# A change to a kernel

A Trainium2 kernel in Tile. Each change is traced through the code before it is run; then its result is given, and at the end why.

## The inputs

From the reference program:

~~~python
D_MODEL = 1024
BATCH = 1
SEQ = 1024
DEPTH = 2
N_A_LAYERS = DEPTH // 2
N_B_LAYERS = DEPTH - N_A_LAYERS
SSM_WIDTH = D_MODEL
GROUP = 16
N_GROUPS = SSM_WIDTH // GROUP
STATE = 64
DT_MIN = 1e-3
DT_MAX = 1e-1
N_HEADS = 16
HEAD_DIM = D_MODEL // N_HEADS
ATTN_WIDTH = N_HEADS * HEAD_DIM
Q_BLOCK = 128
EPS = 1e-6
GRID_W = 64
CTX_LEN = 256
NORM_EPS = 1e-6
ROPE_BASE = 10000.0
NEG_INF = -1e30
A_HEADS = 8
A_KV_HEADS = 2
A_HEAD_DIM = 64
WINDOW = 128
A_BLOCK = 128
B_WIDTH = 512
B_GROUPS = 4
B_CHUNK = 128
C_HEADS = 8
C_Q_LORA = 384
C_KV_LORA = 256
C_NOPE = 64
C_ROPE = 32
C_V = 64
C_BLOCK = 128
D_WIDTH = 512
D_CONV = 3
N_EXPERTS = 16
EXPERT_FF = 1024
EC_FACTOR = 2
A_Q_W = A_HEADS * A_HEAD_DIM
A_KV_W = A_KV_HEADS * A_HEAD_DIM
EVEN_CTX_COLS = 2 * A_KV_W
EVEN_IN = EVEN_CTX_COLS + A_Q_W + 2 * B_WIDTH
EVEN_OUT = A_Q_W + B_WIDTH
ODD_CTX_COLS = C_KV_LORA + C_ROPE
ODD_IN = ODD_CTX_COLS + C_Q_LORA + 3 * D_WIDTH
ODD_OUT = C_HEADS * C_V + D_WIDTH
N_ODD = DEPTH // 2
def setup_inputs(seed=0):
    out = dict(first_inputs(seed))
    for name, value in second_inputs(seed + 1).items():
        if name != "x":
            out[name + "_2"] = value
    return out
def setup_inputs(seed=0):
    import zlib
    import numpy as np
    out = dict(_drawn_inputs(seed))
    spreads = {}
    factors = {'a_norm_g': 8.0,
     'a_mod_b': 6.313,
     'a_A_re': 8.0,
     'a_b_glu': 8.0,
     'kv_norm_g': 8.0,
     'kv_mod_b': 8.0,
     'k_norm_g': 8.0,
     'b_norm_g': 8.0,
     'b_mod_b': 5.692,
     'q_norm_g': 8.0,
     'ctx_2': 3.312,
     'mod_b_2': 3.663,
     'norm2_g_2': 3.68,
     'ev_sink_2': 64.0,
     'ev_sgu_norm_g_2': 22.418,
     'ev_sgu_b_2': 11.843,
     'od_q_norm_g_2': 8.0,
     'od_w_uq_2': 3.658,
     'od_kv_norm_g_2': 8.0,
     'od_conv_w_2': 3.23}
    for name, (base, spread) in spreads.items():
        noise = np.random.default_rng([zlib.crc32(name.encode()), seed]).standard_normal(out[name].shape)
        drawn = base * np.exp(spread * noise) if base else spread * noise
        out[name] = jnp.asarray(drawn.astype(out[name].dtype))
    for name, factor in factors.items():
        out[name] = (out[name] * factor).astype(out[name].dtype)
    return out
~~~

## The kernel

This version passes the check below. Parts that the changes do not touch are left out, as marked.

~~~python
import math
from contextlib import ExitStack
import numpy as np
import concourse.bass as bass
import concourse.tile as tile
from concourse import mybir
F32 = mybir.dt.float32
F32R = mybir.dt.float32r
BF16 = mybir.dt.bfloat16
I32 = mybir.dt.int32
U32 = mybir.dt.uint32
AF = mybir.ActivationFunctionType
OP = mybir.AluOpType
AX = mybir.AxisListType
PSUM = bass.MemoryType.PSUM
DRAM = bass.MemoryType.DRAM
P = 128
D = 1024
KT = D // P
SEQ = 1024
NT = SEQ // P
CTX = 256
NCT = CTX // P
EPS = 1e-6
NEG = -1e30
GROUPS = 64
PAIRS = 32
STEP = 8
CHUNKS = SEQ // STEP
HEADS = 16
HD = 64
NEXP = 16
# ... lines 33 to 39 stand in the diff
    i = np.arange(P)
    cst[:, CI_ID:CI_ID + P] = np.eye(P, dtype=f)
    cst[:, CI_REV:CI_REV + P] = np.eye(P, dtype=f)[:, ::-1]
    caus = np.where(i[None, :] <= i[:, None], f(0), f(NEG))
    prev = np.where(i[None, :] >= i[:, None], f(0), f(NEG))
# ... lines 45 to 50 stand in the diff
        n = rot // 4
        inv = f(10000.0) ** (-np.arange(n, dtype=f) / f(n))
        ang = np.concatenate([row[:, None] * inv, col[:, None] * inv], -1).astype(f)
        c, s = np.cos(ang).astype(f), np.sin(ang).astype(f)
        return np.stack([np.concatenate([c, c], -1), np.concatenate([-s, s], -1)], 0)
    return {"k_cst": cst, "k_caus": caus, "k_prev": prev,
            "k_rope64": rope(64), "k_rope32": rope(32)}
class Act:
    def __init__(self, pool, n, nk=KT, name="a", bufs=2):
        self.pool, self.n, self.nk, self.name, self.bufs = pool, n, nk, name, bufs
        self.hi, self.lo = {}, {}
    def group(self, g):
        if g not in self.hi:
            w = min(512, self.n - g * 512)
            bufs = self.bufs if w == 512 else 1
            for part, tag in ((self.hi, "h"), (self.lo, "l")):
                part[g] = self.pool.tile([P, self.nk, w], F32R, name=f"{self.name}{tag}{w}", bufs=bufs)
        return self.hi[g], self.lo[g]
    def span(self, k, m, cnt):
        hi, lo = self.group(m // 4)
        c = slice(m % 4 * P, (m % 4 + cnt) * P)
        return hi[:, k, c], lo[:, k, c]
class ActK:
    def __init__(self, pool, n):
# ... lines 75 to 81 left out
class Sink:
    def __init__(self, pool, bufs, then):
        self.pool, self.bufs, self.then = pool, bufs, then
    def pair(self):
        return self.pool.tile([P, 2, D], F32, name="xin", bufs=self.bufs)
class Net:
    def __init__(self, ctx, tc, a, out):
        self.ctx, self.tc, self.nc, self.a, self.out = ctx, tc, tc.nc, a, out
        self.cp = self.pool("cst", 1)
        self.sm = self.pool("sm", 2)
# ... lines 92 to 119 left out
    def pool(self, name, bufs, space=None, ctx=None, side=None):
# ... lines 121 to 126 left out
    def load_consts(self):
        nc, cp = self.nc, self.cp
        self.cst = cp.tile([P, CI_END], F32, name="cst")
        nc.sync.dma_start(self.cst, self.a["k_cst"])
        self.id = self.cst[:, CI_ID:CI_ID + P]
        self.rev = self.cst[:, CI_REV:CI_REV + P]
        self.pick = self.cst[:, CI_PICK:CI_PICK + 1]
        self.idb = cp.tile([P, P], BF16, name="idb")
        self.nc.vector.tensor_copy(self.idb, self.id)
# ... lines 136 to 151 left out
    def columns(self, specs, name):
        nc = self.nc
        rows = sum(s[1].shape[0] for s in specs)
        src = self.col_source()
        at, r = {}, 0
        for key, ap in specs:
            k, w = ap.shape
# ... lines 159 to 161 left out
        ps = self.psC.tile([P, 512], F32, name="pC")
        nc.tensor.transpose(ps[:, :rows], src[:rows, :], self.id[:rows, :rows])
# ... lines 164 to 166 left out
    def rstd(self, ssq, n, width, name="rstd", bufs=2):
        nc = self.nc
        v = self.sm.tile([P, 16], F32, name="rs_v")
        nc.vector.tensor_scalar(v[:, :n], ssq, 1.0 / width, EPS, op0=OP.mult, op1=OP.add)
        r = self.sm.tile([P, 16], F32, name=name, bufs=bufs)
        nc.gpsimd.tensor_tensor(r[:, :n], v[:, :n], self.mhalf[:, :n], OP.pow)
        return r[:, :n]
    def load_w(self, W, c0, n):
        return [t for k in range(0, W.shape[0] // P, 2) for t in self.load_w2(W, k, c0, n)]
    def load_w2(self, W, k, c0, n):
        nc = self.nc
        kk = min(2, W.shape[0] // P - k)
# ... lines 179 to 182 left out
        nc.scalar.activation(hi[:, :kk, :n], raw[:, :kk, :n], AF.Copy)
# ... lines 184 to 187 left out
        mm(ps, lhsT=lh, rhs=rh, start=first, stop=False)
        mm(ps, lhsT=lh, rhs=rl, start=False, stop=False)
        return mm(ps, lhsT=ll, rhs=rh, start=False, stop=last)
# ... lines 191 to 215 left out
    def split(self, hi, lo, src):
        self.nc.scalar.activation(hi, src, AF.Copy)
        self.nc.vector.tensor_tensor(lo, src, hi.bitcast(F32), OP.subtract)
    def rms(self, tiles):
        n = len(tiles)
        ssq = self.sm.tile([P, 4], F32, name="ssq")
        for j in range(n):
            junk = self.sm.tile([P, D], BF16, name="junk", bufs=1)
            self.nc.scalar.activation(junk, tiles[j], AF.Square, accum_out=ssq[:, j:j + 1])
        return self.rstd(ssq[:, :n], n, D)
    def norm_steps(self, pool, pair, gs, sh, hT, m0):
        nc = self.nc
        rows = []
        def scale():
            t = pair() if callable(pair) else pair
# ... lines 231 to 234 left out
        def turn(k):
            ps = self.psT.tile([P, 512], F32, name="pT").rearrange("p (i c) -> p i c", i=2)
            h = pool.tile([P, 2, 2 * P], F32, name="htmp", bufs=2)
            for i in range(2):
                for j in range(2):
                    nc.tensor.transpose(ps[:, i, j * P:(j + 1) * P], rows[j][:, (k + i) * P:(k + i + 1) * P], self.id)
            nc.vector.tensor_scalar(h[:, 0], ps[:, 0], gs[:, k:k + 1], sh[:, k:k + 1], op0=OP.mult, op1=OP.add)
            nc.scalar.activation(h[:, 1], ps[:, 1], AF.Identity, scale=gs[:, k + 1:k + 2], bias=sh[:, k + 1:k + 2])
            hi, lo = hT.span(slice(k, k + 2), m0, 2)
            self.split(hi, lo, h)
        return [scale] + [lambda k=k: turn(k) for k in range(0, hT.nk, 2)]
    def load_pair(self, sink, src, t0):
        t = sink.pair()
        self.nc.sync.dma_start(t, src.rearrange("(t p) d -> p t d", p=P)[:, t0:t0 + 2])
        return t
    def to_T(self, pool, rows, kr, hT, m0, k, gs=None, sh=None):
# ... lines 251 to 253 left out
        ps = self.psT.tile([P, 512], F32, name="pT")
        for j in range(cnt):
            nc.tensor.transpose(ps[:, j * P:(j + 1) * P], rows[j][:, kr * P:(kr + 1) * P], self.id)
        src = ps[:, :w]
# ... lines 258 to 266 left out
    def mod_steps(self, W, vecs, part, use):
# ... lines 268 to 273 left out
        def step(q):
            rest()
            c0 = part * D + q * P
            acc = self.mp.tile([P, 2, P], F32, name="macc", bufs=3)
            for h in range(2):
                raw = self.mp.tile([P, 4, P], F32, name="mraw", bufs=2)
                nc.sync.dma_start(raw, W[h * 512:(h + 1) * 512, c0:c0 + P].rearrange("(k p) c -> p k c", p=P))
                for i, v in enumerate(vecs):
                    t = self.mp.tile([P, 4, P], F32, name="mprod")
                    G(t, raw, v[:, 4 * h:4 * h + 4, None].to_broadcast([P, 4, P]), OP.mult)
# ... lines 284 to 295 left out
    def mod_entry(self, out, q, blocks, sel, bias, gain):
        nc = self.nc
        nv, n = len(blocks), len(blocks[0])
        ps = self.mod_psum()[:, :nv * n].rearrange("p (v n) -> p v n", v=nv)
# ... lines 300 to 302 left out
        wide = lambda t: t[:, None, q:q + n].to_broadcast([P, nv, n])
# ... lines 304 to 310 left out
    def mod_row(self, nv, bias, name, gain=None):
        nc = self.nc
        d = self.dram.tile([1, nv, D], F32, name=name)
        n = nv * KT
        box = {}
        def use(q, blocks, sel):
# ... lines 317 to 320 left out
            if q + len(blocks[0]) == KT:
                ps = self.mod_psum()
                nc.tensor.transpose(ps[:n, :P], t[:, :nv].rearrange("p v k -> p (v k)"), self.id)
# ... lines 324 to 327 left out
    def start_a(self, pool, space, rows, W, hT):
# ... lines 329 to 331 left out
        gate_d, gate = self.mod_row(1, c["bA"][:, 16:24], "gateA")
        self.gateA = gate_d[:, 0]
        mod = a["a_mod_w"][0].rearrange("(k p) (v d) -> p k v d", p=P, d=D)
        v32 = pool.tile([P, KT, 32], F32, name="v32")
        nc.vector.tensor_copy(v32, self.sc[:, :, None].to_broadcast([P, KT, 32]))
# ... lines 337 to 344 left out
        rn = self.rstd(ssq, NT, D)
        def scale(k):
            nc.vector.tensor_tensor(rows[k], rows[k], rn[:, :, None].to_broadcast([P, NT, P]), OP.mult)
        acc = [self.psA.tile([P, 2, 512], F32, name="pA") for _ in range(2)]
        w, box = [], {}
        def fetch(k):
# ... lines 351 to 354 left out
            def load(t, i, n):
                for v in range(2):
                    self.started = nc.sync.dma_start(t[:, :, v], mod[:, i:i + n, v, k * P:(k + 1) * P]).ins
            if k < KT - 1:
                load(half, 0, KT)
            else:
                load(half[:, :4], 0, 4)
                with self.tc.issue_after(self.started):
# ... lines 363 to 372 left out
            nc.scalar.activation(box[k], ps[:, :2 * P], AF.Copy)
        def columns(k):
            ps = self.psT.tile([P, 512], F32, name="pT")
            for v in range(2):
                nc.tensor.matmul(ps[:, v:v + 1], lhsT=box[k][:, v * P:(v + 1) * P], rhs=self.pick, start=True, stop=True)
# ... lines 378 to 382 left out
        for k in range(KT):
# ... lines 384 to 386 left out
            for g in range(2):
                ps = self.psT.tile([P, 512], F32, name="pT")
                for j in range(4):
                    nc.tensor.transpose(ps[:, j * P:(j + 1) * P], rows[k][:, 4 * g + j], self.id)
# ... lines 391 to 404 left out
        self.later("gateA", self.mod_steps(a["a_mod_w"][0], [self.sc], 2, gate))
        u = space[:, :2048].rearrange("p (g j c) -> p g j c", g=16, c=16)
        for m in range(0, NT, 2):
            nc.scalar.activation(u[:, :, m:m + 2], acc[m // 4][:, m % 4 // 2].rearrange("p (j g c) -> p g j c", j=2, c=16), AF.Copy)
        return w, u
    def mods_b(self):
# ... lines 411 to 419 left out
        gate_d, gate = self.mod_row(1, c["bB"][:, 16:24], "gateB")
        self.gateB = gate_d[:, 0]
        for key, part, use in (("B", 1, gs), ("B", 0, sh), ("gateB", 2, gate)):
# ... lines 423 to 441 left out
    def bcast_row(self, pool, d, name, bufs=1):
# ... lines 443 to 445 left out
    def load_rows(self, pool, src, t0, n, name="xin", bufs=4):
# ... lines 447 to 453 left out
    def cmul(self, pool, outr, outi, xr, xi, yr, yi, shape, shared=False):
# ... lines 455 to 472 left out
        src = tp.tile([PAIRS, 3, P], F32, name="s5src")
# ... lines 474 to 487 left out
        ps = self.psC.tile([P, 512], F32, name="pC")
# ... lines 489 to 543 left out
    def s5_in_tables(self, tp, ep, pin, bb):
        nc = self.nc
        def step(q):
            ex = ep.tile([P, 2, 4, STEP, 16], F32, name="ex", bufs=2)
            shp = [P, 4, STEP, 16]
# ... lines 549 to 561 left out
    def s5_out_tables(self, tp, pw, bb):
# ... lines 563 to 584 left out
        def step(q):
            cc, dv, bz = box["cc"], box["dv"], box["bz"][q // 4 % 2]
            ca = tp.tile([P, 2, 4, STEP + 1, 16], F32, name="ca", bufs=1)
            shp = [P, 4, STEP + 1, 16]
# ... lines 589 to 611 left out
    def layer_a(self, x_d, follow):
# ... lines 613 to 653 left out
        for half in range(2):
            if half:
                w = self.load_w(a["a_w_in"][0], 512, 512)
            for nb in (2 * half, 2 * half + 1):
# ... lines 658 to 674 left out
                if nb % 2 == 0:
                    S = state()
# ... lines 677 to 734 left out
    def resid_out(self, xT, W, segs, sink):
        nc = self.nc
        with ExitStack() as ctx:
            rp = self.pool("res", 1, ctx=ctx)
# ... lines 739 to 786 left out
    def s5_scan(self, pool, S, w):
# ... lines 788 to 790 left out
        def step(dst, src, m):
            for eng, q, tag in ((self.nc.vector, slice(0, cut), "v"), (self.nc.gpsimd, slice(cut, S.shape[2]), "g")):
                d, s = dst[:, :, q], src[:, :, q]
                shp = list(d.shape)
# ... lines 795 to 811 left out
    def s5_out(self, op, cb, U_d, S, y_d):
        nc = self.nc
        def load(name, src, shape, bufs=1):
# ... lines 815 to 820 left out
        st = S[:, :, cb % 4 * 4:cb % 4 * 4 + 4, 0:CHUNKS]
        if cb < 4:
            st = load("s_in", st, [P, 2, 4, CHUNKS])
# ... lines 824 to 839 left out
        for hf in range(2):
            sl = slice(hf * 512, (hf + 1) * 512)
# ... lines 842 to 847 left out
    def softmax_rows(self, pool, parts, p, rsum, scale=1.0, sink=None):
        nc = self.nc
        n = len(parts)
        st = pool.tile([P, 4], F32, name="st", bufs=8)
# ... lines 852 to 866 left out
    def pv_steps(self, pool, ps_, kts, v, done):
# ... lines 868 to 871 left out
        def av(kt):
# ... lines 873 to 875 left out
            with ExitStack() as order:
                for s in range(2):
                    mm = nc.tensor.matmul(box["acc"][s * 64:(s + 1) * 64, c], lhsT=v(kt, s), rhs=pt[s][:, c],
                                          start=(kt == 0), stop=(kt == last))
                    if s == 0:
                        self.tc.add_manual_dep(mm.ins, copies[1].ins.name, mybir.DependencyInfo(
# ... lines 882 to 932 left out
        ps = self.psT.tile([P, 512], F32, name="pT")
# ... lines 934 to 953 left out
    def layer_b(self, x_d, o_d, hp, hctx, follow):
# ... lines 955 to 960 left out
        fp = self.pool("fB", 1, ctx=fctx)
# ... lines 962 to 996 left out
        def plain(W, nb, hT, dst, hook=None):
# ... lines 998 to 1050 left out
    def forget(self, pool, hT, F_d):
# ... lines 1052 to 1059 left out
        for j in range(2):
            ps = self.psC.tile([P, 512], F32, name="pC")
            sl = slice(j * 512, (j + 1) * 512)
# ... lines 1063 to 1074 left out
        nc.scalar.activation(hi, e, AF.Copy, scale=-1.0)
# ... lines 1076 to 1078 left out
    def fox_units(self, kp, pools, q_d, k_d, v_d, zb_d, F_d, oT):
        nc = self.nc
        vals, keys, qs = {}, {}, {}
# ... lines 1082 to 1085 left out
        def prep(hp_, b):
# ... lines 1087 to 1092 left out
            def kstep():
                if b == 0:
                    vals[hp_] = kp.tile([P, NT, P], F32, name="vp", bufs=2)
# ... lines 1096 to 1127 left out
        def near(hp_, t, pl, rs):
            nk = (t + 1) * P
            S = self.psA.tile([P, 2, 512], F32, name="pA")
# ... lines 1131 to 1133 left out
            st = pools[0].tile([P, 4], F32, name="st", bufs=8)
# ... lines 1135 to 1139 left out
        def far(hp_, s, t, pl, rs):
            nk = (t + 1) * P
            S = self.psA.tile([P, 2, 512], F32, name="pA").rearrange("p a b -> p (a b)")
# ... lines 1143 to 1190 left out
    def window_units(self, ap_, q_d, cat_d, kh, kl, v, sk):
# ... lines 1192 to 1207 left out
        def scores(t, h, pl, st):
# ... lines 1209 to 1213 left out
            S = self.psA.tile([P, 2, 512], F32, name="pA").rearrange("p a b -> p (a b)")
# ... lines 1215 to 1243 left out
        for t in range(TT):
            pl, box = ([], []), {}
            def start(box=box):
                box["st"] = ap_.tile([P, 3, 8], F32, name="stE", bufs=4)
            def sums(box=box):
                st = box["st"]
# ... lines 1250 to 1265 left out
    def even_layer(self, m, x_d, c_d, xo_d, co_d, hp, hctx, follow):
# ... lines 1267 to 1296 left out
        def evq(m, cnt, ps):
            for j in range(cnt):
# ... lines 1299 to 1303 left out
                else:
                    nc.scalar.activation(qt, src, AF.Copy)
# ... lines 1306 to 1315 left out
        nc.sync.dma_start(sg, a["ev_sgu_norm_g_2"][0:1].to_broadcast([P, 512]))
# ... lines 1317 to 1320 left out
        for g in range(4):
            nc.tensor.transpose(pt[:, g * P:(g + 1) * P], ws[:, g], self.id)
        nc.scalar.activation(wsT.rearrange("p g q -> p (g q)"), pt, AF.Copy)
        def evv(m, cnt, ps):
            for j in range(cnt):
# ... lines 1326 to 1329 left out
                st = self.sm.tile([P, 4], F32, name="lnst", bufs=4)
                nc.scalar.activation(vt, ps[:, j], AF.Gelu_apprx_tanh, accum_out=st[:, 0:1])
                nc.vector.tensor_scalar(st[:, 0:1], st[:, 0:1], 1.0 / 512, None, op0=OP.mult)
                nc.vector.tensor_scalar(vt, vt, st[:, 0:1], None, op0=OP.subtract)
                sq = self.sm.tile([P, D], BF16, name="junk", bufs=1)
                nc.scalar.activation(sq[:, :512], vt, AF.Square, accum_out=st[:, 1:2])
                r = self.rstd(st[:, 1:2], 1, 512, name="lnr", bufs=4)
# ... lines 1337 to 1340 left out
                for g in range(4):
                    c = slice(g * P, (g + 1) * P)
# ... lines 1343 to 1348 left out
        def evkv(m, cnt, ps):
            m = last[m]
            for j in range(cnt):
# ... lines 1352 to 1358 left out
                nc.scalar.activation(v[:, t], ps[:, j, 128:256].rearrange("p (h d) -> p h d", d=HD), AF.Copy)
            done = m + cnt
            if done % 4 == 0 or done == TT:
                t0 = (done - 1) // 4 * 4
                w = (done - t0) * P
                for g in range(2):
                    pt = self.psT.tile([P, 512], F32, name="pT")
                    for t in range(t0, done):
                        nc.tensor.transpose(pt[:, (t - t0) * P:(t - t0 + 1) * P],
                                            kst[:, t % 4, g].rearrange("p u d -> p (u d)"), self.id)
# ... lines 1369 to 1374 left out
        def turn_cat(t0, cnt):
            rows = []
            def load():
                for j in range(cnt):
                    r = (self.whi, self.wlo)[j % 2].tile([P, D], F32, name=("whi", "wlo")[j % 2])
# ... lines 1380 to 1382 left out
        with ExitStack() as ctx:
            ap_ = self.pool("aE", 1, ctx=ctx)
            sk = ap_.tile([P, 2, 8], F32, name="sink")
            nc.sync.dma_start(sk[:, 0], a["ev_sink_2"][0:1].to_broadcast([P, 8]))
# ... lines 1387 to 1405 left out
    def mla_units(self, kp, pools, q_d, k_d, v_d, o_d):
# ... lines 1407 to 1410 left out
        src, keys, qs = {}, {}, {}
# ... lines 1412 to 1417 left out
        def turn(hp_, s, nm, dst, t0, cnt):
            ps = self.psT.tile([P, 512], F32, name="pT")
            for j in range(cnt):
                nc.tensor.transpose(ps[:HW, j * P:(j + 1) * P], src[hp_][nm][:, t0 + j, s], self.id)
            self.split(dst[0], dst[1], ps[:HW, :cnt * P])
# ... lines 1423 to 1443 left out
        def scores(hp_, s, t, pl, rs):
            b, j = divmod(t, 4)
            q, k = qs[hp_, s, b], keys[hp_, s]
            S = self.psA.tile([P, 2, 512], F32, name="pA").rearrange("p a b -> p (a b)")
            S2 = self.psT.tile([P, 512], F32, name="pT")
            c = slice(j * P, (j + 1) * P)
# ... lines 1450 to 1455 left out
        def weigh(rs, box):
            box["r"] = pools[0].tile([P, 512], F32, name="oto", bufs=2)
            nc.scalar.activation(box["r"], self.down(rs, 4), AF.Copy)
# ... lines 1459 to 1482 left out
    def odd_layer(self, m, x_d, c_d, xo_d, follow):
# ... lines 1484 to 1503 left out
        with ExitStack() as c2:
# ... lines 1505 to 1507 left out
            def evc(b, ps):
                nc.scalar.activation(u[:, b], ps.rearrange("p a b -> p (a b)"), AF.Copy)
# ... lines 1510 to 1524 left out
        rp = self.pool("rO", 1, ctx=rctx, side="right")
        kvp = self.pool("kvO", 1, ctx=kvctx, side="right")
        kvT, qT = Act(kvp, NTOK, 2, "kv"), Act(rp, SEQ, 3, "q")
        kr = kvp.tile([P, TT, RO], F32, name="kr")
        rt = rp.tile([P, 2, NT, RO], F32, name="ropeO")
        for i in range(2):
            nc.sync.dma_start(rt[:, i], a["k_rope32"][i].rearrange("(t p) d -> p t d", p=P))
        with ExitStack() as c2:
            ep = self.pool("eO", 1, ctx=c2)
            def low_rank(width, dst, gcol, tag):
                nk = width // P
                def fn(m0, cnt, ps):
                    sq = ep.tile([P, width], F32, name="lsq", bufs=1)
                    ss = self.sm.tile([P, 4], F32, name="lss")
# ... lines 1539 to 1542 left out
                    for j in range(cnt):
                        t = ep.tile([P, width], F32, name="lrow", bufs=3)
                        nc.scalar.activation(t, ps[:, j, 0:width], AF.Copy, scale=r[:, j:j + 1])
                        rows.append(t)
                    for k in range(nk):
                        pt = self.psT.tile([P, 512], F32, name="pT")
                        for j in range(cnt):
                            nc.tensor.transpose(pt[:, j * P:(j + 1) * P], rows[j][:, k * P:(k + 1) * P], self.id)
                        h = ep.tile([P, 2 * P], F32, name="lh", bufs=2)
                        nc.vector.tensor_scalar(h[:, :cnt * P], pt[:, :cnt * P], gcol[:, k:k + 1], None, op0=OP.mult)
                        hi, lo = dst.span(k, m0, cnt)
# ... lines 1554 to 1568 left out
        with kvctx:
            ep = self.pool("uO", 1, ctx=kvctx, side="right")
            for nb in range(2):
                def evk(m0, cnt, ps, nb=nb):
                    for j in range(cnt):
# ... lines 1574 to 1576 left out
                        nc.scalar.activation(kt[:, :, 0:NO], kv[:, :, 0:NO], AF.Copy)
                        nc.vector.tensor_copy(kt[:, :, NO:], kr[:, t, None, :].to_broadcast([P, 4, RO]))
                        nc.sync.dma_start(k_d[t, :, nb * 4:(nb + 1) * 4], kt)
                        vt = ep.tile([P, 4, NO], F32, name="vt", bufs=3)
                        nc.scalar.activation(vt, kv[:, :, NO:], AF.Copy)
# ... lines 1582 to 1585 left out
        with ExitStack() as c2:
            ep = self.pool("vO", 1, ctx=c2, side="right")
            self.rate = (0, 0)
            for nb in range(2):
# ... lines 1590 to 1592 left out
                def evq(m0, cnt, ps, nb=nb):
                    for j in range(cnt):
# ... lines 1595 to 1597 left out
                        nc.scalar.activation(qt[:, :, 0:NO], q4[:, :, 0:NO], AF.Copy)
# ... lines 1599 to 1620 left out
    def router(self, rp, wr, mv):
        nc = self.nc
        src = self.sm.tile([P, P], F32, name="colsrc", bufs=1)
        for i, key in enumerate(("gs2", "sh2")):
            nc.sync.dma_start(src[i * KT:(i + 1) * KT], mv[key][0].rearrange("(k p) -> k p", p=P))
        ps = self.psC.tile([P, 512], F32, name="pC")
        nc.tensor.transpose(ps[:, :2 * KT], src[:2 * KT], self.id[:2 * KT, :2 * KT])
        cols = rp.tile([P, 2, KT], F32, name="rcols", bufs=2)
        nc.vector.tensor_copy(cols.rearrange("p a b -> p (a b)"), ps[:, :2 * KT])
        w = [rp.tile([P, KT, NEXP], F32, name=f"rw{i}", bufs=2) for i in range(2)]
        for i in range(2):
            nc.vector.tensor_tensor(w[i], wr, cols[:, i, :, None].to_broadcast([P, KT, NEXP]), OP.mult)
        ones = rp.tile([P, P], F32, name="rones")
        nc.gpsimd.memset(ones, 1.0)
        ps = self.psC.tile([P, 512], F32, name="pC")
        for k in range(KT):
            nc.tensor.matmul(ps[:, :NEXP], lhsT=ones, rhs=w[1][:, k], start=(k == 0), stop=(k == KT - 1))
        add = rp.tile([P, NEXP], F32, name="radd", bufs=2)
        nc.vector.tensor_copy(add, ps[:, :NEXP])
        return w[0], add
    def route_steps(self, rp, pair, t0, router, affine, af, h_d, put, spare):
        nc = self.nc
        hold = {}
        rows = [pair[:, j] for j in range(2)]
        def start():
            hold["r"] = self.rms(rows)
        def logits(k):
            if k == 0:
                hold["pl"] = self.psC.tile([P, 512], F32, name="pC")
            pt = self.psT.tile([P, 512], F32, name="pT")
            for i in range(2):
                for j in range(2):
                    nc.tensor.transpose(pt[:, (2 * i + j) * P:(2 * i + j + 1) * P],
                                        rows[j][:, (k + i) * P:(k + i + 1) * P], self.id)
            ht = rp.tile([P, 512], F32, name="h2t", bufs=2)
            if k % 4:
                nc.vector.tensor_copy(ht, pt)
            else:
                nc.scalar.activation(ht, pt, AF.Copy)
            for i in range(2):
                for j in range(2):
                    nc.tensor.matmul(hold["pl"][:, j * NEXP:(j + 1) * NEXP], lhsT=ht[:, (2 * i + j) * P:(2 * i + j + 1) * P],
                                     rhs=router[0][:, k + i], start=(k + i + j == 0), stop=(k + i + j == KT))
        def soft():
            A = af[:, t0:t0 + 2]
            st = self.sm.tile([P, 2, 2], F32, name="rmx")
            for j in range(2):
                nc.vector.scalar_tensor_tensor(A[:, j], hold["pl"][:, j * NEXP:(j + 1) * NEXP], hold["r"][:, j:j + 1],
                                               router[1], op0=OP.mult, op1=OP.add)
            nc.vector.tensor_reduce(st[:, 0], A, AX.X, OP.max, negate=True)
# ... lines 1671 to 1681 stand in the diff
            wide = lambda v: v[:, None, :].to_broadcast([P, 2, D])
            if spare:
                for j, t in enumerate(rows):
                    for v, op in ((r[:, j:j + 1].to_broadcast([P, D]), OP.mult), (gs, OP.mult), (sh, OP.add)):
                        nc.gpsimd.tensor_tensor(t, t, v, op)
            else:
                for j, t in enumerate(rows):
                    nc.vector.scalar_tensor_tensor(t, t, r[:, j:j + 1], gs, op0=OP.mult, op1=OP.mult)
                nc.vector.tensor_tensor(pair, pair, wide(sh), OP.add)
            nc.sync.dma_start(h_d.rearrange("(t p) d -> p t d", p=P)[:, t0:t0 + 2], pair)
        return [start] + [lambda k=k: logits(k) for k in range(0, KT, 2)] + [soft, norm]
    def top(self, fp, rp, work, rows, cap, tag):
        nc = self.nc
        vals = fp.tile([rows, cap], F32, name="tv" + tag)
        idx = fp.tile([rows, cap], U32, name="ti" + tag)
        work = [work, rp.tile([P, 512], F32, name="h2t", bufs=2)[:work.shape[0], :work.shape[1]]]
        n = cap // 8
        c = [slice(r * 8, r * 8 + 8) for r in range(n)]
        for r in range(n + 1):
            if r < n:
                nc.vector.max(vals[:, c[r]], work[r % 2])
            if r:
                nc.vector.max_index(idx[:, c[r - 1]], vals[:, c[r - 1]], work[(r - 1) % 2])
            if r + 1 < n:
# ... lines 1706 to 1711 stand in the diff
        halves = w.shape[0] == NEXP
        n = 2 * cap if halves else cap
        gate = fp.tile([n, NEXP], F32, name="gt" + tag)
        idx = fp.tile([n, NEXP], I32, name="ix" + tag)
        if halves:
            v, fi = self.top(fp, rp, w, NEXP, cap, tag)
            both = fp.tile([NEXP, 2, 2, cap], F32, name="bh" + tag)
            nc.vector.tensor_copy(both[:, 0], v[:, None, :].to_broadcast([NEXP, 2, cap]))
            for i in range(2):
                nc.vector.tensor_scalar(both[:, 1, i], fi, 2.0, float(i), op0=OP.mult, op1=OP.add)
            ps = self.psT.tile([P, 512], F32, name="pT")
            for i in range(2):
                nc.tensor.transpose(ps[:n, i * NEXP:(i + 1) * NEXP], both[:, i].rearrange("e h c -> e (h c)"),
                                    self.id[:NEXP, :NEXP])
# ... lines 1726 to 1741 stand in the diff
        nc.vector.tensor_tensor(mk, s[:, 0, 0:16], rv[:, 0], OP.is_ge)
        nc.vector.tensor_tensor(gate, s[:, 0, 0:16], rv[:, 0], OP.max)
# ... lines 1744 to 1750 stand in the diff
        key = lambda k: f"{layer}{k}"
        with ExitStack() as ctx:
            fp = self.pool("ff", 1, ctx=ctx, side="right")
            rctx = ExitStack()
            rp = self.pool("rt", 1, ctx=rctx, side="right")
            wr = fp.tile([P, KT, NEXP], F32, name="wr")
# ... lines 1757 to 1764 stand in the diff
                wc = fp.tile([NEXP, CTX], F32, name="wkc")
            self.require(key("gs2"), key("sh2"))
            rows = {}
            def affine(v):
                if v not in rows:
                    rows[v] = [self.bcast_row(rp, m[v][k], k + "b") for k in ("gs2", "sh2")]
                return rows[v]
            routers = [self.router(rp, wr, mv) for mv in m[:1 if c_d is None else 2]]
# ... lines 1773 to 1787 stand in the diff
            ep = self.pool("fe", 1, ctx=ctx)
            ring = [(raw_pool, "fraw", nraw)] * nraw + [(self.wraw, "wraw", 3)] * 3
            turn, tiles = [0], []
            extra = {} if c_d is not None else dict(zip((7, 14, 15, 27), ("g", "gt0", "gt1", "y")))
            self.require(key("gate2"))
            m5 = self.bcast_row(ep, m[0]["gate2"], "m5")
            if c_d is not None:
                m5c = ep.tile([2 * CCAP, 512], F32, name="m5c")
                for i in range(2):
                    nc.sync.dma_start(m5c[i * CCAP:(i + 1) * CCAP],
                                      m[1]["gate2"][0:1, i * 512:(i + 1) * 512].to_broadcast([CCAP, 512]))
                half_rows = lambda d: d.rearrange("t (h c) -> (t h) c", h=2)
            def wtile(W, k):
                i = len(tiles)
                tiles.append(k)
                if i in extra:
                    raw = ep.tile([P, D], F32, name=extra[i], bufs=2 if extra[i] == "y" else 1)
                else:
                    pool, name, bufs = ring[turn[0] % len(ring)]
                    turn[0] += 1
                    raw = pool.tile([P, D], F32, name=name, bufs=bufs)
                nc.sync.dma_start(raw, W[k * P:(k + 1) * P])
                hi = self.whi.tile([P, D], F32R, name="whi")
                lo = self.wlo.tile([P, D], F32R, name="wlo")
                if len(early) < layer:
                    early.append(k)
                    nc.scalar.activation(hi, raw, AF.Copy)
                    nc.gpsimd.tensor_tensor(lo, raw, hi.bitcast(F32), OP.subtract)
                elif out is not None and len(tiles) > 46 * KT and k in (0, 2, 5):
                    nc.scalar.activation(hi, raw, AF.Copy)
                    nc.gpsimd.tensor_tensor(lo, raw, hi.bitcast(F32), OP.subtract)
                elif len(early) < 4 + layer:
                    early.append(k)
                    nc.scalar.activation(hi, raw, AF.Copy, scale=one)
# ... lines 1822 to 1827 left out
            nc.vector.tensor_scalar(one, idx[:, 0:1], 0, None, op0=OP.is_ge)
            def matT(rows, xt):
                for b in range(2):
                    ps = self.psT.tile([P, 512], F32, name="pT")
                    for j in range(4):
                        k = 4 * b + j
                        nc.tensor.transpose(ps[:, j * P:(j + 1) * P], rows[:, k * P:(k + 1) * P], self.id)
                    sl = slice(4 * b, 4 * b + 4)
                    self.split(xt[0][:, sl].rearrange("p k s -> p (k s)"), xt[1][:, sl].rearrange("p k s -> p (k s)"), ps)
            def matTc(rows, xc):
                ps = self.psT.tile([P, 512], F32, name="pT")
                n = 2 * CCAP
                for k in range(4):
                    nc.tensor.transpose(ps[:, k * n:(k + 1) * n], rows[:, k * P:(k + 1) * P], self.id[:n, :n])
                nc.scalar.activation(xc.rearrange("p (h k) s -> p k h s", h=2),
                                     ps[:, :4 * n].rearrange("p (k h s) -> p k h s", k=4, h=2), AF.Copy)
            chain = []
            def product(W, xt, xc, hook=None):
                with ExitStack() as order:
                    if chain:
                        order.enter_context(self.tc.issue_after(chain[-1]))
# ... lines 1849 to 1851 left out
                    for k in range(KT):
# ... lines 1853 to 1856 left out
                        for n in range(2):
                            c = slice(n * 512, (n + 1) * 512)
                            last = self.mm3(ps[:, n], xt[0][:, k], xt[1][:, k], hi[:, c], lo[:, c], k == 0, k == KT - 1)
                cs = None
                if xc is not None:
                    with self.tc.issue_after(last.ins):
# ... lines 1863 to 1867 left out
                    chain.append(last.ins)
                    cs = ep.tile([2 * CCAP, 512], F32, name="cs", bufs=2)
                    nc.scalar.activation(cs, pc[64:128], AF.Copy)
# ... lines 1871 to 1873 left out
            def fetch(e):
                xs = ep.tile([P, D], F32, name="xs", bufs=1)
                nc.gpsimd.indirect_dma_start(out=xs, out_offset=None, in_=h_d,
                                             in_offset=bass.IndirectOffsetOnAxis(ap=idx[:, e:e + 1], axis=0))
# ... lines 1878 to 1880 left out
                if c_d is not None:
                    xsc = ep.tile([2 * CCAP, 512], F32, name="xsc", bufs=1)
                    nc.gpsimd.indirect_dma_start(out=xsc, out_offset=None, in_=half_rows(hc_d),
                                                 in_offset=bass.IndirectOffsetOnAxis(ap=idxc[:, e:e + 1], axis=0))
                    xcs[e] = ep.tile([P, KT, CCAP], F32, name="xc", bufs=2)
                    matTc(xsc, xcs[e])
            def first(e):
                pa, ca = product(a["exp_w1_2"][layer, e], xts[e], xcs[e])
                gs[e] = ep.tile([P, D], F32, name="g", bufs=1)
                nc.scalar.activation(gs[e], pa, AF.Silu)
                if ca is not None:
                    cgs[e] = ep.tile([2 * CCAP, 512], F32, name="cg", bufs=1)
                    nc.scalar.activation(cgs[e], ca, AF.Silu)
            def second(e):
# ... lines 1895 to 1899 left out
                if cb is not None:
                    nc.vector.tensor_tensor(cgs[e], cb, cgs[e], OP.mult)
                    gcs[e] = ep.tile([P, KT, CCAP], F32, name="gc", bufs=1)
                    matTc(cgs[e], gcs[e])
            def third(e):
                hook = None
                if out is not None and e == NEXP - 1:
# ... lines 1907 to 1909 left out
                y = ep.tile([P, D], F32, name="y", bufs=2)
                nc.vector.scalar_tensor_tensor(y, py, gate[:, e:e + 1], m5, op0=OP.mult, op1=OP.mult)
                if out is not None and e == NEXP - 1:
                    nc.vector.tensor_tensor(lastx[0], lastx[0], y, OP.add)
                    final_norm(lastx[0])
                    nc.gpsimd.indirect_dma_start(out=out, out_offset=bass.IndirectOffsetOnAxis(ap=idx[:, e:e + 1], axis=0),
                                                 in_=lastx[0], in_offset=None)
                    return
                nc.gpsimd.indirect_dma_start(out=x_d, out_offset=bass.IndirectOffsetOnAxis(ap=idx[:, e:e + 1], axis=0),
                                             in_=y, in_offset=None, compute_op=OP.add)
                if cy is not None:
                    nc.vector.scalar_tensor_tensor(cy, cy, gatec[:, e:e + 1], m5c, op0=OP.mult, op1=OP.mult)
                    nc.gpsimd.indirect_dma_start(out=half_rows(c_d), out_offset=bass.IndirectOffsetOnAxis(ap=idxc[:, e:e + 1], axis=0),
# ... lines 1923 to 1925 left out
            def final_norm(t):
                ssq = self.sm.tile([P, 4], F32, name="ssq")
                junk = self.sm.tile([P, D], BF16, name="junk", bufs=1)
                nc.scalar.activation(junk, t, AF.Square, accum_out=ssq[:, 0:1])
                r = self.rstd(ssq[:, 0:1], 1, D)
                nc.vector.scalar_tensor_tensor(t, t, r, fgs[0], op0=OP.mult, op1=OP.mult)
            def final_load():
                lastx.append(ep.tile([P, D], F32, name="xs", bufs=1))
                nc.gpsimd.indirect_dma_start(out=lastx[0], out_offset=None, in_=x_d,
                                             in_offset=bass.IndirectOffsetOnAxis(ap=idx[:, NEXP - 1:NEXP], axis=0))
                fgs.append(raw_pool.tile([P, D], F32, name="fraw", bufs=nraw))
                nc.sync.dma_start(fgs[0], a["final_g_2"].rearrange("(o d) -> o d", o=1)[0:1].to_broadcast([P, D]))
            def final_row(t):
                r = raw_pool.tile([P, D], F32, name="fraw", bufs=nraw)
# ... lines 1940 to 1945 left out
            for e in range(NEXP):
                if e + 1 < NEXP:
                    fetch(e + 1)
                second(e)
                if e + 1 < NEXP:
# ... lines 1951 to 1979 left out
    def forward(self):
        scr = lambda n, name: self.dram.tile([n, D], F32, name=name)
# ... lines 1982 to 2001 left out
def kernel(**inputs):
# ... lines 2003 to 2007 left out
    aps = {n: nc.dram_tensor(n, v.shape, mybir.dt.from_np(v.dtype), kind="ExternalInput").ap() for n, v in arrays.items()}
    out = nc.dram_tensor("out", (1, SEQ, D), F32, kind="ExternalOutput").ap()
# ... lines 2010 to 2014 left out
~~~

## The check

Each version is built for the chip and then run in the instruction-level simulator with its race detector on. The run must end, and the outputs must be finite and agree with the reference within bounds. A version can fail by a data race, a semaphore race, a deadlock, NaN or inf, wrong values, a read of memory that it has not written, or a refusal by the build. The simulator fills memory that was never written with NaN and refuses most reads of bytes that still belong to an earlier tile. Tile gives a tile its slot at its first write; tiles of one tag take their slots in the order in which the code first writes them, while other ready work may be reordered; a deadlock over slots is found when the kernel is built.

## Change 1, to the kernel above

~~~diff
--- before.py
+++ after.py
@@ -33,7 +33,7 @@
 CAP = 128
 CCAP = 32
 FF = 1024
-CI_ID, CI_REV, CI_PICK, CI_SAME, CI_END = 0, 128, 256, 258, 274
+CI_ID, CI_REV, CI_PICK, CI_SAME, CI_AHEAD, CI_END = 0, 128, 256, 258, 274, 280
 def shape_constants():
     f = np.float32
     cst = np.zeros((P, CI_END), f)
@@ -45,6 +45,10 @@
     cst[::32, CI_PICK] = 1.0
     cst[16::32, CI_PICK + 1] = 1.0
     cst[i, CI_SAME + i % 16] = 1.0
+    for r in range(3):
+        on = (i % 64 // 16 > r).astype(f)
+        cst[:, CI_AHEAD + r] = on
+        cst[:, CI_AHEAD + 3 + r] = 5.0 * (on - 1.0)
     def rope(rot):
         row = np.repeat(np.arange(SEQ // 64, dtype=f), 64)
         col = np.tile(np.arange(64, dtype=f), SEQ // 64)
@@ -1671,11 +1675,15 @@
             for j in range(2):
                 nc.scalar.activation(A[:, j], A[:, j], AF.Exp, bias=st[:, 0, j:j + 1], accum_out=st[:, 1, j:j + 1])
             nc.vector.reciprocal(st[:, 1], st[:, 1])
-            nc.vector.tensor_tensor(A, A, st[:, 1, :, None].to_broadcast([P, 2, NEXP]), OP.mult)
+            n = put.shape[0]
+            shp = [P, 2, n // NEXP, NEXP]
+            many = rp.tile([P, 2, n], F32, name=f"many{n}", bufs=2)
+            nc.vector.tensor_tensor(many.rearrange("p j (c e) -> p j c e", e=NEXP), A[:, :, None, :].to_broadcast(shp),
+                                    st[:, 1, :, None, None].to_broadcast(shp), OP.mult)
             ps = self.psT.tile([P, 512], F32, name="pT")
             for j in range(2):
-                nc.tensor.transpose(ps[:NEXP, j * P:(j + 1) * P], A[:, j], self.id)
-            nc.scalar.activation(put, ps[:NEXP, :2 * P], AF.Copy)
+                nc.tensor.transpose(ps[:n, j * P:(j + 1) * P], many[:, j], self.id)
+            nc.scalar.activation(put, ps[:n, :2 * P], AF.Copy)
         def norm():
             gs, sh = affine()
             r = hold["r"]
@@ -1706,6 +1714,27 @@
                 nc.vector.match_replace(work[(r + 1) % 2], vals[:, c[r]], work[r % 2], -1.0)
         fi = fp.tile([rows, cap], F32, name="tf" + tag)
         nc.vector.tensor_copy(fi, idx)
+        return vals, fi
+    def top_ahead(self, fp, rp, work, tag):
+        nc = self.nc
+        vals = fp.tile([P, 32], F32, name="tv" + tag)
+        idx = fp.tile([P, 32], U32, name="ti" + tag)
+        work = [work, self.sm.tile([P, D], BF16, name="junk", bufs=1).bitcast(F32)]
+        ahead = self.cst[:, CI_AHEAD:CI_AHEAD + 6]
+        for r in range(-3, 13):
+            src, dst = work[r % 2], work[(r + 1) % 2]
+            c = slice(2 * r, 2 * r + 8)
+            v = vals[:, c] if r >= 0 and r % 4 == 0 else rp.tile([P, 8], F32, name="m8" + tag, bufs=2)
+            nc.vector.max(v, src)
+            if r < 0:
+                nc.vector.tensor_scalar(v, v, ahead[:, r + 3:r + 4], ahead[:, r + 6:r + 7], op0=OP.mult, op1=OP.add)
+            if r < 12:
+                nc.vector.match_replace(dst, v, src, -1.0)
+            if r >= 0 and r % 4 == 0:
+                nc.vector.max_index(idx[:, c], v, src)
+        fi = fp.tile([P, 32], F32, name="tf" + tag)
+        nc.vector.tensor_copy(fi, idx)
+        nc.vector.tensor_scalar(fi[64:128], fi[64:128], 512.0, None, op0=OP.add)
         return vals, fi
     def choose(self, fp, rp, w, cap, tag):
         nc = self.nc
@@ -1726,16 +1755,18 @@
             nc.vector.tensor_copy(gate, ps[:n, 0:NEXP])
             nc.vector.tensor_copy(idx, ps[:n, NEXP:2 * NEXP])
             return gate, idx
-        v, fi = self.top(fp, rp, w, 48, cap, tag)
-        nc.vector.tensor_scalar(fi[32:48], fi[32:48], 512.0, None, op0=OP.add)
+        pair = self.top_ahead(fp, rp, w, tag)
         ps = self.psT.tile([P, 512], F32, name="pT")
-        nc.tensor.transpose(ps[:, 0:48], v, self.id[:48, :48])
-        nc.tensor.transpose(ps[:, 48:96], fi, self.id[:48, :48])
-        s = fp.tile([P, 2, 48], F32, name="sl" + tag)
-        nc.vector.tensor_copy(s.rearrange("p a b -> p (a b)"), ps[:, :96])
+        pick = self.id.rearrange("p (h c e) -> p c h e", h=2, c=4)
+        for c in range(4):
+            for i in range(2):
+                nc.tensor.matmul(ps[32 * c:32 * c + 32, 32 * i:32 * i + 32].rearrange("p (h e) -> p h e", h=2),
+                                 lhsT=pair[i], rhs=pick[:, c], start=(i == 0), stop=(i == 1))
+        s = fp.tile([P, 2, 32], F32, name="sl" + tag)
+        nc.vector.tensor_copy(s.rearrange("p a b -> p (a b)"), ps[:, :64])
         pr = self.psT.tile([P, 512], F32, name="pT")
         for i in range(2):
-            nc.tensor.matmul(pr[:, i * NEXP:(i + 1) * NEXP], lhsT=self.rev, rhs=s[:, i, 32:48], start=True, stop=True)
+            nc.tensor.matmul(pr[:, i * NEXP:(i + 1) * NEXP], lhsT=self.rev, rhs=s[:, i, 16:32], start=True, stop=True)
         rv = fp.tile([P, 2, NEXP], F32, name="rv" + tag)
         nc.vector.tensor_copy(rv.rearrange("p a b -> p (a b)"), pr[:, :2 * NEXP])
         mk = fp.tile([P, NEXP], F32, name="mk" + tag)
@@ -1744,7 +1775,7 @@
         df = fp.tile([P, NEXP], F32, name="df" + tag)
         nc.vector.tensor_tensor(df, s[:, 1, 0:16], rv[:, 1], OP.subtract)
         nc.vector.tensor_tensor(df, df, mk, OP.mult)
-        nc.vector.tensor_tensor(idx, df, rv[:, 1], OP.add)
+        self.chosen = nc.vector.tensor_tensor(idx, df, rv[:, 1], OP.add).ins
         return gate, idx
     def ffn(self, layer, m, x_d, c_d, out=None):
         nc, a = self.nc, self.a
@@ -1757,8 +1788,7 @@
             nc.sync.dma_start(wr, a["router_w_2"][layer].rearrange("(k p) e -> p k e", p=P))
             h_d = self.dram.tile([SEQ, D], F32, name=f"h2_d{layer}")
             af = fp.tile([P, NT, NEXP], F32, name="af")
-            w = fp.tile([48, 512], F32, name="wk")
-            nc.vector.memset(w, 0.0)
+            w = fp.tile([P, 512], F32, name="wk")
             if c_d is not None:
                 hc_d = self.dram.tile([CTX, D], F32, name="h2c_d")
                 afc = fp.tile([P, NCT, NEXP], F32, name="afc")
@@ -1773,15 +1803,17 @@
             def then(t, pair):
                 if t < NT:
                     g, c = t // 4, t % 4 * P
-                    args = (t, routers[0], lambda: affine(0), af, h_d, w[32 * g:32 * g + 16, c:c + 2 * P], t >= 4)
+                    args = (t, routers[0], lambda: affine(0), af, h_d, w[64 * g:64 * g + 64, c:c + 2 * P], t >= 4)
                 else:
                     args = (0, routers[1], lambda: affine(1), afc, hc_d, wc, True)
                 self.front += self.route_steps(rp, pair, *args)
             yield Sink(rp, 3, then)
             self.flush()
-            gate, idx = self.choose(fp, rp, w, CAP, "l")
+            with self.tc.high_priority():
+                gate, idx = self.choose(fp, rp, w, CAP, "l")
             if c_d is not None:
-                gatec, idxc = self.choose(fp, rp, wc, CCAP, "c")
+                with self.tc.issue_after(self.chosen):
+                    gatec, idxc = self.choose(fp, rp, wc, CCAP, "c")
             rctx.close()
             nraw = 18 if c_d is not None else 21
             raw_pool = self.pool("fraw", nraw, ctx=ctx)
~~~

### Trace

1. The diff, hunk by hunk.
 - Constants: `CI_AHEAD` = 274, `CI_END` = 280. Six columns are added to `k_cst`, which `load_consts` brings in with one DMA.
 - `shape_constants`: columns 274..276 hold `on`, and columns 277..279 hold `5.0 * (on - 1.0)`.
 - `soft` in `route_steps`: a new tile `many{n}` of [128, 2, n] replaces the in-place scaling of `A`. The transposes now give n rows.
 - `top` returns directly. A new `top_ahead` has tiles `tv`, `ti`, `tf`, `m8` and a view of the `junk` tag of pool `sm`.
 - `choose`: eight matmuls into one `pT` bank replace two transposes. `s` becomes [128, 2, 32].
 - `self.chosen` records the instruction that writes `idx`.
 - `ffn`: `w` grows from 48 to 128 partitions and its memset goes. `put` becomes `w[64*g:64*g+64, ...]`. `choose` runs under `high_priority`, and the second one under `issue_after`.

2. Constants. `i % 64 // 16` is the copy number c of partition i, from 0 to 3. `on` for r = 0, 1, 2 is 1 where c > r. The offset column is 0 where on and -5 where off. Column 274+3+2 = 279 is the last of 280, so the indices fit. The `load_consts` DMA writes them before any reader, as an ordinary tile dependency.

3. `soft`. Is `w` covered, now that the memset is gone? For the latent rows n = 64, so `shp` is [128, 2, 4, 16], and `many[:, j]` is [128, 64] with column c*16+e. The transpose gives `ps[:64, j*128:...]`. The ACT copy goes to `w[64g:64g+64, c:c+256]`. With t = 0, 2, 4, 6, g is 0, 0, 1, 1 and c is 0, 256, 0, 256. All 128 partitions by 512 columns are written, so the memset is not needed. Start partition 64 is a quadrant boundary.
 - For the context rows `put` is `wc`, 16 rows, so n = 16, c has count 1, and the old result follows.
 - `A` is no longer normalised in `af`. No printed line reads `af` apart from `soft` itself.

4. `choose`'s matmuls. `lhsT=pair[i]` is [128, 32], so M = 32. `pick[:, c]` takes columns h*64 + c*16 + e, 32 in all. The output is at partitions 32c, columns 32i..32i+31. Is the start flag safe? For each c, i = 0 has start and clears that quadrant's bits in the bank. i = 1 has no start and writes columns 32..63, whose bits are clear. The Trainium skill's PSUM page says that a matmul without `first_mm` overwrites where the bit is clear, so the index columns come out plain. Different c lie in different quadrants. The evacuation `ps[:, :64]` reads 128 partitions, all written. This closes.

5. What should `top_ahead` deliver? Copy c should drop 8c leading values before round 0, then record at r = 0, 4, 8, 12 into columns 0, 8, 16, 24. Column 8q+j would then hold rank 32q+8c+j. Slot 32c+8q+j pairs through `rev` with slot 127 minus it, whose rank is 127 minus the first rank. The merge of the two halves is therefore sound if the rounds run as meant. An off copy's `v` becomes -5, which matches nothing, so `match_replace` only copies.

6. The rounds by hand. `work = [work, self.sm.tile([P, D], BF16, name="junk", bufs=1).bitcast(F32)]`: entry 0 is the filled `w`, entry 1 a fresh tile of 128 by 512 fp32 words. The loop is `for r in range(-3, 13)` with `src, dst = work[r % 2], work[(r + 1) % 2]`.
 - r = -3: in Python -3 % 2 = 1 and -2 % 2 = 0. So `src` is the fresh `junk` and `dst` is `w`.
 - r = -2: `src` is `w`, `dst` is `junk`.
 - r = -1: `src` is `junk`, `dst` is `w`.
 - r = 0: `src` is `w`. r = 12: `src` is `w`, and no replace follows.

 Does any line write `junk` before r = -3 reads it? The first instruction is `nc.vector.max(v, src)` with `src` the fresh tile. Between the `sm.tile` call and that instruction stands only the slice `ahead`, which issues nothing. Earlier `junk` tiles, such as those of `rms`, are other tiles of the same tag; their bytes are not this tile's. So nothing has written this tile at its first read.

7. The consequence of that round. After the scaling, `nc.vector.match_replace(dst, v, src, -1.0)` writes `dst` = `w` from the unwritten source. This destroys the router weights that `put` laid there, before any instruction of `top_ahead` has read them. The loss is certain on every schedule, since it follows from loop arithmetic, and `high_priority` or `issue_after` cannot alter it.

 Could the parity be harmless through an even number of leading rounds? There are three, -3, -2 and -1, so the start falls on odd parity. The old `top` began at r = 0 with `work[0]`, so its list order was right there; here the same order meets an odd start. The suspicion stands.

8. Remaining places. `m8` has two slots, with one live at a time plus its successor on the same engine; it closes by the in-order writes of VectorE. `fi[64:128]` gets 512, matching half h = 1 at partitions 64..127. `self.chosen` is set in the latent `choose` before the context `choose` reads it; the `halves` branch returns before setting it, which does no harm. `issue_after` adds an edge only from instructions on the engine of that VectorE instruction, a later one after an earlier one, so no cycle shows.

9. Weighing. The only certain fault is step 6: the first `max` of `top_ahead` reads a tile of tag `junk` that no instruction has written. The lost weights of step 7, with the wrong or non-finite values they would bring, come after that read. The forecast is a refused read of unwritten or stale memory. A different report is possible if the builder itself objects to a tile read before its first write, but the cause is the same read.

Verdict before the run: it reads memory that it has not written, or goes out of bounds (chance of passing: 3 in 100).

### Result

The version read memory that it had not written, or went out of bounds.

~~~text
RuntimeError: Attempt to read data for sbuf tensor junk_18975 (id: 2948) accessed memory that's potentially conflicting with
  - junk_13761 (line 227, 
~~~

## Trying a fix

Step 6 found it: `junk_18975` is the fresh tile that `max` reads at r = -3; `junk_13761` is an earlier tile on those bytes (the message is cut after line 227). The filled `w` must be entry 1, since -3 % 2 = 1. `top` starts at 0 and is sound.

~~~diff
--- before.py
+++ after.py
@@ -1720,5 +1720,5 @@
         vals = fp.tile([P, 32], F32, name="tv" + tag)
         idx = fp.tile([P, 32], U32, name="ti" + tag)
-        work = [work, self.sm.tile([P, D], BF16, name="junk", bufs=1).bitcast(F32)]
+        work = [self.sm.tile([P, D], BF16, name="junk", bufs=1).bitcast(F32), work]
         ahead = self.cst[:, CI_AHEAD:CI_AHEAD + 6]
         for r in range(-3, 13):
~~~

Round -3 now reads `w` and fills all 512 words of `junk`; every later round reads what the previous one wrote, and round 12 ends on `junk`. No tile or instruction is added. Remaining risks are the eight matmuls that share a bank, the first write to `junk` through a bitcast view, and the order under `high_priority`. The ranks and the `rev` pairing close by hand, so a pass is likely. Chance of passing: 91 in 100.

The patched version passed the check.

The run confirms that the swapped entries cure the fault: round -3 now takes the filled `w`. The patch adds no order and gives up no part of the change. The patched version was not run on a chip. The bank shared by eight matmuls passed, but no run tested that hunk alone.

## Why change 1 failed

The deciding rule comes from the check: Tile gives a tile its slot at its first write, and most reads of bytes that still belong to an earlier tile are refused. With `bufs=1` the tag `junk` has one slot, so a new tile read before its first write meets an earlier tile's bytes. Before the change `top` protected this order of entries by starting at r = 0, where the filled entry is the source. A chip would route wrongly (not run): by the code, the first `match_replace` overwrites `w` with whatever the `junk` slot held, before the router weights are read.

The trace in hindsight. The forecast was right. Step 6 decided it, by evaluating -3 % 2 = 1; step 7 rightly adds that `w` is overwritten unread.

Step 6 is false in one detail. "Stands only the slice `ahead`" passes over the `c` slice and the `rp.tile` call for `m8`; neither issues an instruction. "Their bytes are not this tile's" is right about the contents, but with `bufs=1` the tiles share one slot in memory.

Step 8 is false in its reason: `m8` "closes by the in-order writes of VectorE". The Trainium skill's VectorE page says that back-to-back dependent reads on one engine can be stale without a wait; Tile's semaphores order them. It also errs on the reader of `self.chosen`: the `ffn` line `with self.tc.issue_after(self.chosen):` reads it, not the context `choose`; the order it states still holds.

The result settles the parity doubt. The pass of the patched version supports the pairing of step 5 and the start flags of step 4 in the simulator.

To carry over. When a ping-pong loop over two buffers is given a new starting index, evaluate the modulo at the first trip, negative values included, and check that the first source is the buffer that already holds data.
